# A change to a kernel

A Trainium2 kernel in raw Bass. Each change is traced through the code before it is run; then its result is given, and at the end why.

## The inputs

From the reference program:

~~~python
D_MODEL = 1024
BATCH = 1
SEQ = 256
DEPTH = 2
MIX_W = 512
N_BRANCH = 4
POOL_WINDOWS = (2, 4, 8, 16)
POOL_GROUPS = 4
POOL_GW = MIX_W // POOL_GROUPS
ATT_HEADS = 8
ATT_KV_HEADS = 2
HEAD_DIM = 64
ROPE_DIM = HEAD_DIM // 4
ROPE_THETA = 500000.0
IDX_HEADS = 8
IDX_DIM = 32
IDX_ROPE_DIM = IDX_DIM // 4
TOPK_MAX = 256
Q_BLOCK = 128
CONV_KERNEL = 31
SSM_HEADS = 8
SSM_HEAD_DIM = 64
SSM_GROUPS = 2
SSM_STATE = 64
SSM_CONV = 4
SSM_XBC = MIX_W + 2 * SSM_GROUPS * SSM_STATE
SSM_CHUNK = 128
D_FF = 2816
N_EXPERTS = 8
TOP_K = 2
D_FF_EXPERT = 3584
N_DENSE = (DEPTH + 1) // 2
N_MOE = DEPTH // 2
NORM_EPS = 1e-6
SPLIT_SIZES = (MIX_W, ATT_HEADS * HEAD_DIM, 2 * ATT_KV_HEADS * HEAD_DIM, IDX_HEADS * IDX_DIM, IDX_DIM, IDX_HEADS,
               2 * MIX_W, MIX_W, SSM_XBC, SSM_HEADS, N_BRANCH * D_MODEL)
IN_W = sum(SPLIT_SIZES)
kernel_name = 'hybrid_pool_dsa_conformer_ssd_moe'
~~~

The reference program's inputs, by name, type and shape:

~~~text
x: float32 [1, 256, 1024]
norm_mix: float32 [2, 1024]
w_in: float32 [2, 1024, 7984]
pool_w: float32 [2, 4, 128, 128]
pool_scale: float32 [2, 512]
conv_dw: float32 [2, 31, 512]
conv_b: float32 [2, 512]
conv_ln_g: float32 [2, 512]
conv_ln_b: float32 [2, 512]
ssm_conv_w: float32 [2, 4, 768]
ssm_conv_b: float32 [2, 768]
ssm_dt_bias: float32 [2, 8]
ssm_a_log: float32 [2, 8]
ssm_d: float32 [2, 8]
ssm_norm: float32 [2, 512]
w_br: float32 [2, 4, 512, 1024]
w_out: float32 [2, 1024, 1024]
norm_ffn: float32 [2, 1024]
ffn_w_gate: float32 [1, 1024, 2816]
ffn_w_up: float32 [1, 1024, 2816]
ffn_w_down: float32 [1, 2816, 1024]
moe_router: float32 [1, 1024, 8]
moe_w_gate: float32 [1, 8, 1024, 3584]
moe_w_up: float32 [1, 8, 1024, 3584]
moe_w_down: float32 [1, 8, 3584, 1024]
final_norm: float32 [1024]
~~~

## The kernel

This version passes the check below. Parts that the changes do not touch are left out, as marked.

~~~python
import numpy as np
import concourse.bass as bass
from concourse import mybir
from contextlib import ExitStack
D = 1024
T = 256
NB = T // 128
KT = D // 128
MIX = 512
MG = MIX // 128
F_DENSE = 2816
F_EXP = 3584
# ... lines 13 to 40 left out
CHUNKS = [("a", 2, "A"), ("gt", 2, "A"), ("kiwi", 2, "A"), ("kvqi", 2, "A"), ("q", 2, "A"), ("pool", 2, "A"),
# ... lines 42 to 44 left out
          ("g1h0", 2, "A"), ("g1h1", 2, "A"), ("br1h0", 1, "D"), ("br1h1", 1, "D"),
# ... lines 46 to 60 left out
for _n, _w in (("ident", 128), ("tri", 128), ("ones", 128), ("strict", 128), ("rotq", 128), ("roti", 128),
# ... lines 62 to 71 left out
    _c += _w
NPARAM = _c
A_P, A_YPAD, A_CACC, A_QK, A_IDX = 0, 2176, 3320, 4344, 5624
A_KI, A_V, A_UPAD, A_XBCP, A_XBC, A_Z, A_GATES = 6392, 6904, 7160, 8248, 9802, 11338, 12362
A_SCORE, A_MASK, A_MISC = 14410, 14794, 15178
A_END = 15178 + 400
A_RAW = 0
A_SG, A_HID = 3 * PANEL, 3 * PANEL + 1024
def build(nc, x_d, gains_d, consts_d, params_d, w_in, w_br, w_out, fg, fu, fd, mg, mu, md, out_d):
    f32, f32r, i32 = mybir.dt.float32, mybir.dt.float32r, mybir.dt.int32
    ALU, ACT, AX = mybir.AluOpType, mybir.ActivationFunctionType, mybir.AxisListType
    ctx = ExitStack()
    with ctx:
        def sb(name, shape, dt=f32):
            return ctx.enter_context(nc.sbuf_tensor(name, shape, dt))
        def sem(name):
            return ctx.enter_context(nc.semaphore(name))
        raw_ring = sb("raw_ring", [128, MRING * PANEL])
        hi_ring = sb("hi_ring", [128, HRING, PANEL], f32r)
        lo_ring = sb("lo_ring", [128, HRING, PANEL], f32r)
        x = sb("x", [128, NB, D])
        hT_hi = sb("hT_hi", [128, KT, T], f32r)
        hT_lo = sb("hT_lo", [128, KT, T], f32r)
        act_hi = sb("act_hi", [128, 2048], f32r)
        act_lo = sb("act_lo", [128, 2048], f32r)
        hid_hi = sb("hid_hi", [128, 2, STEP_F], f32r)
        hid_lo = sb("hid_lo", [128, 2, STEP_F], f32r)
        pick = sb("pick", [128, NB, 128], f32r)
        pickT = sb("pickT", [128, NB, 128], f32r)
        ident_r = sb("ident_r", [128, 128], f32r)
        rt_hi = sb("rt_hi", [128, 64], f32r)
        rt_lo = sb("rt_lo", [128, 64], f32r)
        consts = sb("consts", [128, NCONST])
        params = sb("params", [128, NPARAM])
        gain = sb("gain", [128, D])
        mrg = sb("mrg", [128, 2 * D])
        arena = sb("arena", [128, A_END])
        small = sb("small", [128, 64])
        meta = sb("meta", [1, 4], i32)
        pairs = [ctx.enter_context(nc.psum_tensor(f"pair{i}", [128, 1024], f32)) for i in range(2)]
        aux = ctx.enter_context(nc.psum_tensor("aux", [128, 2048], f32))
        def C(n):
            return consts[:, CONSTS[n][0]:CONSTS[n][0] + CONSTS[n][1]]
        def W(n, i=0, k=1):
            o = PARAMS[n][0]
            return params[:, o + i:o + i + k]
        def ar(o, n):
            return arena[:, o:o + n]
        def ar3(o, a, b):
            return arena[:, o:o + a * b].rearrange("p (a b) -> p a b", b=b)
        def raw(slot):
# ... lines 123 to 128 stand in the diff
        x_in, ident_in, const_in, param_in, gain_in, stored = sem("x_in"), sem("ident_in"), sem("const_in"), sem("param_in"), sem("gain_in"), sem("stored")
        hi_ready, lo_ready, panel_used = sem("hi_ready"), sem("lo_ready"), sem("panel_used")
        emptied = {"A": sem("emptied_by_act"), "D": sem("emptied_by_dve")}
        v_done, a_done = sem("v_done"), sem("a_done")
        names = ["squared", "meaned", "rooted", "normed", "turned", "hT_hi_done", "hT_lo_done",
                 "ki_turned", "ki_copied", "rotated", "roped", "k_swapped", "k_copied", "indexed", "relued", "scored",
                 "masked", "glued", "conved", "ln_summed", "centred", "ln_squared", "ln_varied", "ln_rooted",
                 "ln_scaled", "ln_sig", "pooled", "pool_mixed", "branch_f", "branch_hi", "branch_lo", "merged_done",
                 "merged_hi", "merged_lo", "logits_done", "logits_read", "negmax_done", "exped", "probs_done",
                 "probs_turned", "probs_copied", "attended", "att_copied", "xbc_sig", "xbc_done",
                 "dt_abs", "dt_exp", "dt_plus", "dt_ln", "dt_done", "a_exp", "xs_turned", "xd_done", "cb_done", "cbm_done",
                 "acol_done", "acol_read", "arow_done", "arow_read", "decay_exp", "mixm_done", "y_done", "y_read", "z_sig",
                 "gated", "rms_squared", "rms_summed", "rms_rooted", "merge_read", "out_read",
                 "gu_silu", "hid_done", "hid_hi_done", "hid_lo_done", "hid_turned", "down_done", "down_read",
                 "router_split", "routed_T", "routed_copied", "routed", "route_read", "route_exp", "masks_done", "counted", "tables_done", "pick_done",
                 "pick_turned", "pickT_done", "gathered", "hx_hi_done", "hx_lo_done", "oe_hi_done", "oe_lo_done",
                 "scattered", "x_added", "meta_done", "hN_hi_done", "hN_lo_done", "final_done", "ident_done", "pads_done",
                 "extra_done", "router_hi", "xbc_tap", "one_set", "z_done", "dense_added"]
        S = {n: sem(n) for n in names}
        block = ctx.enter_context(nc.Block())
        MIX_BASE = [0, MIX_PANELS + DENSE_PANELS]
        DENSE_BASE = MIX_PANELS
        EXP_BASE = MIX_BASE[1] + MIX_PANELS
        uses = [0] * FRING
        MSLOT = [[], []]
        DENSE_USE0, EXP_USE0 = None, None
        for L in range(2):
            for i in range(MIX_PANELS):
                s = i % MRING
                MSLOT[L].append((s, uses[s]))
                uses[s] += 1
            if L == 0:
                DENSE_USE0 = list(uses)
                for i in range(DENSE_PANELS):
                    uses[i % FRING] += 1
            else:
                EXP_USE0 = list(uses)
        MREADY = [{}, {}]
        last_user = {}
        def ev(L, name):
            who = CHUNKS[CH_INDEX[name]][2]
            n = sum(1 for c in CHUNKS[:CH_INDEX[name] + 1] if c[2] == who)
            return emptied[who], L * (N_EVA if who == "A" else N_EVD) + n
        def pair_of(name):
            return pairs[CH_INDEX[name] % 2]
        def used_after(L, name):
            return MIX_BASE[L] + CH_PANEL[name] + CHUNKS[CH_INDEX[name]][1]
        def pos_a(s):
            return 3 * s - 1 if not (isinstance(s, int) and s == 0) else 0
        def pos_d(s, n):
            return 3 * n - 1 if isinstance(s, int) and s == n - 1 else 3 * s + 4
# ... lines 180 to 297 left out
        def _(act):
# ... lines 299 to 303 left out
            def to_hi(p, slot, use, cols, h=None):
# ... lines 305 to 307 left out
                nc.scalar.activation(hi_ring[:, h, 0:cols], raw(slot)[:, 0:cols], ACT.Copy).then_inc(hi_ready, 1)
# ... lines 309 to 324 left out
            def norm_hi(n):
                for j in range(4):
                    act.wait_ge(S["turned"], 4 * n + j + 1)
                    nc.scalar.activation(hT_hi[:, 2 * j:2 * j + 2, :].rearrange("p k t -> p (k t)"),
                                         aux[:, j * 512:(j + 1) * 512], ACT.Copy).then_inc(S["hT_hi_done"], 1)
            def mixer(L):
# ... lines 331 to 341 left out
                def evac(out, in_, func=ACT.Copy, scale=1.0, last=False):
# ... lines 343 to 352 left out
                if L == 0:
                    act.wait_ge(ident_in, 16)
                    nc.scalar.activation(ident_r[:, :], C("ident"), ACT.Copy).then_inc(S["ident_done"], 1)
                after("a")
                evac(ar(A_P, 1024), pair_of("a")[:, :], last=True)
                after("gt")
                evac(ar(A_P + 1024, 1024), pair_of("gt")[:, :], ACT.Sigmoid, last=True)
                after("kiwi")
                g = pair_of("kiwi")
                for b in range(NB):
                    evac(ar3(A_KI + b * 128, 4, 32), g[:, b * 40:b * 40 + 32].unsqueeze(1).broadcast_to([128, 4, 32]))
# ... lines 364 to 372 left out
                evac(ar3(A_UPAD, 4, PPAD + T)[:, :, PPAD:], pair_of("pool")[:, :].rearrange("p (g t) -> p g t", t=T), last=True)
                act.wait_ge(S["ki_turned"], L + 1)
                nc.scalar.activation(ar(A_IDX + 512, 256), aux[:, 0:256], ACT.Copy).then_inc(S["ki_copied"], 1)
                after("xbc0")
                evac(ar3(A_XBCP, 6, SPAD + T)[:, 0:4, SPAD:], pair_of("xbc0")[:, :].rearrange("p (g t) -> p g t", t=T), last=True)
                after("xbc1")
                g = pair_of("xbc1")
                evac(ar3(A_XBCP, 6, SPAD + T)[:, 4:6, SPAD:], g[:, 0:512].rearrange("p (g t) -> p g t", t=T))
# ... lines 381 to 387 left out
                def branch_hi(i, src=A_UPAD):
                    nc.scalar.activation(act_hi[:, (i % 2) * 1024:(i % 2 + 1) * 1024], ar(src, 1024), ACT.Copy)\
                       .then_inc(S["branch_hi"], 1)
                def relu(b):
                    act.wait_ge(S["indexed"], 2 * L + b + 1)
                    if b == 0:
                        act.wait_ge(S["pooled"], L + 1)
                    else:
                        act.wait_ge(S["scored"], 2 * L + b)
                    w = 128 * (b + 1)
                    nc.scalar.activation(ar3(A_P, 8, w).rearrange("p (h j) w -> p j h w", j=4),
                                         aux[:, :].rearrange("p (j c) -> p j c", j=4)[:, :, 0:2 * w]
                                         .rearrange("p j (h w) -> p j h w", w=w), ACT.Relu).then_inc(S["relued"], 1)
                act.wait_ge(S["centred"], L + 1)
                nc.scalar.activation(ar(A_YPAD, 1024), ar(A_CACC, 1024), ACT.Square).then_inc(S["ln_squared"], 1)
                act.wait_ge(S["dt_abs"], L + 1)
                nc.scalar.activation(ar(A_MISC + 48, 16), ar(A_MISC + 48, 16), ACT.Exp, scale=-1.0).then_inc(S["dt_exp"], 1)
                nc.scalar.activation(ar(A_MISC + 112, 8), W("a_log", 0, 8), ACT.Exp).then_inc(S["a_exp"], 1)
                act.wait_ge(S["dt_plus"], L + 1)
                nc.scalar.activation(ar(A_MISC + 80, 16), ar(A_MISC + 64, 16), ACT.Ln).then_inc(S["dt_ln"], 1)
                after("z")
                evac(ar(A_Z, 1024), pair_of("z")[:, :], last=True)
                act.wait_ge(*ev(L, "lnvar"))
                nc.scalar.activation(ar(A_MISC + 128, T), ar(A_MISC + 128, T), ACT.Sqrt).then_inc(S["ln_rooted"], 1)
                hi_upto(CH_PANEL["g2h1"] + 1)
                act.wait_ge(S["ln_scaled"], L + 1)
                for g in range(MG):
                    ins = nc.scalar.activation(ar(A_YPAD + g * T, T), ar(A_CACC + g * T, T), ACT.Sigmoid,
                                               scale=W("ln_g", g), bias=W("ln_b", g))
                ins.then_inc(S["ln_sig"], 1)
                gate("g2h0")
                hi_upto(CH_PANEL["br2h1"])
                act.wait_ge(S["branch_f"], 2 * L + 1)
                branch_hi(0, A_CACC)
                act.wait_ge(S["k_swapped"], L + 1)
                nc.scalar.activation(ar(A_KI, 256), aux[:, 0:256], ACT.Copy).then_inc(S["k_copied"], 1)
                gate("g2h1")
                relu(0)
                act.wait_ge(S["pool_mixed"], L + 1)
                for g in range(MG):
                    ins = nc.scalar.activation(ar(A_UPAD + g * T, T), pair_of("pooly")[:, g * T:(g + 1) * T], ACT.Copy,
                                               scale=W("pool_scale", g))
                ins.then_inc(emptied["A"], 1)
                act.wait_ge(*ev(L, "pooly"))
                branch_hi(1)
                hi_upto(25)
                relu(1)
                hi_upto(26)
                def exps(u):
                    j, b = u % 4, u // 4
# ... lines 438 to 451 stand in the diff
                    nc.scalar.activation(ar(A_UPAD + j * T + b * 128, 128), aux[:, 1536 + j * 128:1664 + j * 128], ACT.Copy)\
                       .then_inc(S["att_copied"], 1)
                act.wait_ge(S["branch_lo"], 4 * L + 2)
                for u in range(8):
                    hi_upto(UNIT_PANEL + u + 2)
# ... lines 457 to 464 stand in the diff
                        gate("g0h1", "br2h1")
                    if u == 6:
                        gate("g1h0", "br0h0")
# ... lines 468 to 473 stand in the diff
                gate("g1h1", "br0h1")
                def decay(h):
                    act.wait_ge(S["arow_read"], 8 * L + h + 1)
                    e = A_YPAD + (h % 2) * 384
                    nc.scalar.activation(ar(e, 384), ar(e, 384), ACT.Exp).then_inc(S["decay_exp"], 1)
                for h in range(8):
                    if h % 2 == 0:
                        hi_upto(HEAD_PANEL + h // 2 + 3)
                    decay(h)
                gate("g3h0", "br1h0")
                hi_upto(CH_PANEL["br3h0"] + 1)
                act.wait_ge(S["gated"], L + 1)
                nc.scalar.activation(ar(A_P, 1024), ar(A_XBCP, 1024), ACT.Square).then_inc(S["rms_squared"], 1)
                act.wait_ge(*ev(L, "rmsum"))
                nc.scalar.activation(ar(A_MISC + 128, T), ar(A_MISC + 128, T), ACT.Sqrt).then_inc(S["rms_rooted"], 1)
                act.wait_ge(S["branch_f"], 2 * L + 2)
                branch_hi(3)
                gate("g3h1", "br1h1")
                hi_upto(CH_PANEL["out0"] + 1)
                for h in range(2):
                    hi_upto(CH_PANEL["out0"] + 2 + h)
                    act.wait_ge(*ev(L, f"br3h{h}"))
                    act.wait_ge(panel_used, used_after(L, f"br{BR_ORDER[2 + h]}h1"))
                    nc.scalar.activation(act_hi[:, h * 1024:(h + 1) * 1024], mrg[:, h * 1024:(h + 1) * 1024], ACT.Copy)\
                       .then_inc(S["merged_hi"], 1)
                hi_upto(MIX_PANELS)
            def ffn_stream(base, use0, n, silu, hid_hi_op, ahead=False, start=lambda: None, middle=lambda: None, last=lambda: None):
                def hi(c, i):
                    slot = c % FRING
                    to_hi(base + c + 6 * i, slot, use0(slot) + c // FRING + i, PANEL, (BASE_MOD[0] + c) % HRING)
                def step(s0, i):
                    silu(s0, i)
                    if s0 < n - 1:
                        hi(3 * s0 + 3, i)
                        if s0 == 1:
                            middle()
                        hid_hi_op(s0, i)
                        hi(3 * s0 + 4, i)
                        if s0 < n - 2:
                            hi(3 * s0 + 5, i)
                    else:
                        hi(3 * n - 1, i)
                        hid_hi_op(s0, i)
                        last()
                if not ahead:
                    hi(0, 0)
                    hi(1, 0)
                start()
                hi(2, 0)
                step(0, 0)
# ... lines 524 to 544 left out
            def dense_hid_hi(s0, i):
# ... lines 546 to 549 left out
                nc.scalar.activation(act_hi[:, o:o + 512], ar(A_HID + o, 512), ACT.Copy).then_inc(S["hid_hi_done"], 1)
# ... lines 551 to 554 left out
            nc.scalar.activation(rt_hi[:, :], W("router", 0, 64), ACT.Copy).then_inc(S["router_hi"], 1)
# ... lines 556 to 559 left out
            nc.scalar.activation(act_hi[:, :], mrg[:, :], ACT.Copy).then_inc(S["hN_hi_done"], 1)
            act.wait_ge(S["routed_T"], 1)
            nc.scalar.activation(arena[0:8, A_MISC:A_MISC + 256], aux[0:8, 1024:1280], ACT.Copy).then_inc(S["routed_copied"], 1)
            act.wait_ge(S["route_read"], 1)
            nc.scalar.activation(small[:, 12:14], small[:, 10:12], ACT.Exp).then_inc(S["route_exp"], 1)
            def hx_hi(j):
                act.wait_ge(S["gathered"], j + 1)
                nc.scalar.activation(hT_hi[:, 0:4, :].rearrange("p k t -> p (k t)"), aux[:, 1024:2048], ACT.Copy)\
                   .then_inc(S["hx_hi_done"], 1)
            def expert(j, first=False):
# ... lines 570 to 577 left out
                def hid_hi_op(s0, i):
# ... lines 579 to 581 left out
                    nc.scalar.activation(hid_hi[:, s0 % 2, :], pairs[s0 % 2][:, 512:512 + STEP_F], ACT.Copy)\
                       .then_inc(S["hid_hi_done"], 1)
                def pickT_copy():
                    act.wait_ge(S["pick_turned"], j + 1)
                    nc.scalar.activation(pickT[:, :, :].rearrange("p b t -> p (b t)"), aux[:, 1024:1280], ACT.Copy)\
# ... lines 587 to 589 left out
            def output_hi(j):
                act.wait_ge(panel_used, EXP_BASE + (j + 1) * EXP_PANELS)
                nc.scalar.activation(hT_hi[:, 4:8, :].rearrange("p k t -> p (k t)"), aux[:, 0:1024], ACT.Copy)\
# ... lines 593 to 611 left out
        def _(pe):
# ... lines 613 to 621 left out
            def norm(n):
                if n == 0:
                    pe.wait_ge(ident_in, 16)
                for b in range(NB):
                    pe.wait_ge(S["normed"], 2 * n + b + 1)
                    for k in range(KT):
                        ins = pe.transpose(aux[:, k * T + b * 128:k * T + (b + 1) * 128], hN[:, b, k * 128:(k + 1) * 128],
                                           C("ident"))
                        if b == NB - 1 and k % 2:
                            ins.then_inc(S["turned"], 1)
            def mixer(L):
# ... lines 633 to 653 left out
                def t_panel(name, kh, groups=4, width=512):
                    g = pair_of(name)
                    if kh == 0:
                        free(name)
                    if name == "a":
                        pe.wait_ge(S["hT_lo_done"], 8 * L + 2 * kh + 2)
                    def body(w):
                        for i in range(groups):
                            ins = t_block(g[:, i * T:(i + 1) * T], w, i * 128, kh, kh == 0 and i % 2 == 0)
                        if name == "xbc1":
                            for b in range(NB):
                                ins = n_block(g[:, 512 + b * 8:520 + b * 8], w, 256, 8, b, kh, kh == 0 and b == 0)
                        return ins
                    panel(width, body)
                def t_chunk(name, groups=4, width=512):
                    for kh in range(2):
                        t_panel(name, kh, groups, width)
# ... lines 671 to 693 left out
                for b in range(NB):
                    ins = pe.transpose(aux[:, b * 128:(b + 1) * 128], ar(A_KI + b * 128, 128), C("ident"))
# ... lines 696 to 701 left out
                for i in range(8):
                    src = ar(A_IDX + i * T, T) if i < 3 else ar(A_QK + (i - 3) * T, T)
                    ins = pe.matmul(aux[:, i * T:(i + 1) * T], C("roti") if i < 3 else C("rotq"), src, start=True, stop=True)
                ins.then_inc(S["rotated"], 1)
                t_chunk("xbc1", 2, 264)
                t_panel("z", 0)
                free("lnsum")
                pe.wait_ge(S["conved"], 4 * CONV_W * (L + 1))
                for g in range(MG):
                    ins = pe.matmul(pair_of("lnsum")[:, 0:T], C("ones"), ar(A_CACC + g * T, T), start=(g == 0), stop=(g == 3))
                ins.then_inc(S["ln_summed"], 1)
                t_panel("z", 1)
                free("lnvar")
                pe.wait_ge(S["ln_squared"], L + 1)
                for g in range(MG):
                    ins = pe.matmul(pair_of("lnvar")[:, 0:T], C("ones"), ar(A_YPAD + g * T, T), start=(g == 0), stop=(g == 3))
                ins.then_inc(S["ln_varied"], 1)
                t_chunk("g2h0")
                t_chunk("g2h1")
                pe.wait_ge(S["roped"], L + 1)
                pe.matmul(aux[:, 0:256], C("swap"), ar(A_QK + 1024, 256), start=True, stop=True).then_inc(S["k_swapped"], 1)
                def index(b):
                    w = 128 * (b + 1)
                    if b == 0:
                        pe.wait_ge(S["k_copied"], L + 1)
                    else:
                        pe.wait_ge(S["relued"], 2 * L + 1)
                    for h in range(8):
                        r = 32 * (h % 4)
                        ins = pe.matmul(aux[:, 512 * (h % 4) + (h // 4) * w:512 * (h % 4) + (h // 4 + 1) * w],
                                        arena[r:r + 32, A_IDX + (h // 4) * T + b * 128:A_IDX + (h // 4) * T + (b + 1) * 128],
                                        arena[r:r + 32, A_IDX + 512:A_IDX + 512 + w], start=True, stop=True)
                    ins.then_inc(S["indexed"], 1)
                index(0)
                free("pooly")
                pe.wait_ge(S["pooled"], L + 1)
                for g in range(MG):
                    o = A_UPAD + g * (PPAD + T) + PPAD
                    ins = pe.matmul(pair_of("pooly")[:, g * T:(g + 1) * T], W("pool_w", g * 128, 128), ar(o, T),
                                    start=True, stop=True)
                ins.then_inc(S["pool_mixed"], 1)
                def branch_panel(i, h):
                    name = f"br{BR_ORDER[i]}h{h}"
                    pe.wait_ge(S["branch_lo"], 4 * L + i + 1)
                    free(name)
                    def body(w):
                        for g in range(4):
                            for k in range(4):
                                o = (i % 2) * 1024 + k * T
                                ins = split_mm(pair_of(name)[:, g * T:(g + 1) * T],
                                               (w[0][:, k, g * 128:(g + 1) * 128], w[1][:, k, g * 128:(g + 1) * 128]),
                                               (act_hi[:, o:o + T], act_lo[:, o:o + T]), k == 0 and g % 2 == 0, k == 3)
                        return ins
                    panel(512, body)
                branch_panel(0, 0)
                index(1)
                branch_panel(0, 1)
                t_panel("g0h0", 0)
                def logits(u):
                    j, b = u % 4, u // 4
                    w = 128 * (b + 1)
                    pe.wait_ge(S["relued"], 2 * L + 2)
                    if u:
                        pe.wait_ge(S["logits_read"], 8 * L + u)
                    for r in range(2):
                        kv = j // 2
                        ko = A_QK + 1024 if kv == r else A_KI
                        ins = pe.matmul(aux[:, r * 512:r * 512 + w],
# ... lines 770 to 784 stand in the diff
                    o = 1536 + j * 128
# ... lines 786 to 792 stand in the diff
                          lambda: branch_panel(1, 0), lambda: branch_panel(1, 1),
                          lambda: t_panel("g1h0", 0), lambda: t_panel("g1h0", 1), lambda: t_panel("g1h1", 0)]
# ... lines 795 to 807 stand in the diff
                    bT, cT = A_XBC + 4 * T, A_XBC + 5 * T
                    pe.matmul(aux[:, o:o + 256], arena[r:r + 64, bT:bT + 128], arena[r:r + 64, cT:cT + 256], start=True, stop=True)
# ... lines 810 to 816 stand in the diff
                pe.matmul(aux[:, 0:8], C("tri"), da[:, 0, :], start=True, stop=True)
                pe.matmul(aux[:, 8:16], C("ones"), da[:, 0, :], start=True, stop=False)
                pe.matmul(aux[:, 8:16], C("tri"), da[:, 1, :], start=False, stop=True).then_inc(S["acol_done"], 1)
                def arows(g):
                    if g == 0:
                        pe.wait_ge(S["acol_read"], L + 1)
                    else:
                        pe.wait_ge(S["arow_read"], 8 * L + 4)
                    for i in range(4):
                        h = 4 * g + i
                        o = i * 256
                        pe.matmul(aux[:, o:o + 256], da[:, 0, h:h + 1].broadcast_to([128, 128]),
                                  consts[:, CONSTS["tri"][0]:CONSTS["tri"][0] + 256], start=True, stop=False)
                        ins = pe.matmul(aux[:, o + 128:o + 256], da[:, 1, h:h + 1].broadcast_to([128, 128]), C("tri"),
                                        start=False, stop=True)
                    ins.then_inc(S["arow_done"], 1)
                def yhead(h):
                    pe.wait_ge(S["mixm_done"], 8 * L + h + 1)
                    if h == 0:
                        pe.wait_ge(S["cbm_done"], L + 1)
                    r, o = 64 * (h % 2), 1024 + (h // 2) * 256
                    m = A_P + 1024 + (h % 2) * 384
                    pe.matmul(aux[r:r + 64, o:o + 256], ar(A_P + h * 64, 64), ar(m, 256), start=True, stop=False)
                    ins = pe.matmul(aux[r:r + 64, o + 128:o + 256], ar(A_P + 512 + h * 64, 64), ar(m + 256, 128),
                                    start=False, stop=True)
                    ins.then_inc(S["y_done"], 1)
                arows(0)
                beside = [lambda: branch_panel(2, 0), lambda: branch_panel(2, 1), lambda: t_panel("g3h0", 0),
                          lambda: t_panel("g3h0", 1)]
                for k in range(4):
                    beside[k]()
                    if k == 1:
                        arows(1)
                    yhead(2 * k)
                    yhead(2 * k + 1)
                t_panel("g3h1", 0)
                free("rmsum")
                pe.wait_ge(S["rms_squared"], L + 1)
                for g in range(MG):
                    ins = pe.matmul(pair_of("rmsum")[:, 0:T], C("ones"), ar(A_P + g * T, T), start=(g == 0), stop=(g == 3))
                ins.then_inc(S["rms_summed"], 1)
                t_panel("g3h1", 1)
                branch_panel(3, 0)
                branch_panel(3, 1)
                for h in range(2):
                    name = f"out{h}"
                    free(name)
                    for kh in range(2):
                        pe.wait_ge(S["merged_lo"], 2 * L + kh + 1)
                        def body(w):
                            for b in range(NB):
# ... lines 868 to 940 left out
            for b in range(NB):
                ins = pe.transpose(aux[:, b * 8:b * 8 + 8], arena[0:8, A_MISC + b * 128:A_MISC + (b + 1) * 128],
                                   consts[0:8, CONSTS["ident"][0]:CONSTS["ident"][0] + 8])
# ... lines 944 to 946 left out
            pe.matmul(aux[:, 512:520], C("strict"), m0, start=True, stop=True)
            pe.matmul(aux[:, 520:528], C("ones"), m0, start=True, stop=False)
            pe.matmul(aux[:, 520:528], C("strict"), m1, start=False, stop=True)
            pe.matmul(aux[:, 528:536], C("ones"), m0, start=True, stop=False)
            pe.matmul(aux[:, 528:536], C("ones"), m1, start=False, stop=True).then_inc(S["counted"], 1)
# ... lines 952 to 959 left out
            def expert(j, first=False):
# ... lines 961 to 973 left out
                def turn(s0, i):
                    pe.wait_ge(S["hid_done"], d0 + s0 + 2 * i + 1)
                    for k in range(2):
                        ins = pe.transpose(pairs[s0 % 2][:, 512 + k * 128:640 + k * 128],
                                           ar(A_HID + (s0 % 2) * 512 + k * 128, 128), C("ident"))
# ... lines 979 to 1034 left out
        def _(dve):
# ... lines 1036 to 1061 left out
            def mixer(L, add_dense=None):
# ... lines 1063 to 1075 left out
                upad = ar3(A_UPAD, 4, PPAD + T)
                ypad = ar3(A_YPAD, 4, CPAD + T)
                xpad = ar3(A_XBCP, 6, SPAD + T)
# ... lines 1079 to 1087 left out
                link(nc.vector.tensor_tensor(ypad[:, :, CPAD:], ar3(A_P, 4, T), ar3(A_P + 1024, 4, T), ALU.mult))
                c0 = 4 * CONV_W * L
                for t in range(CONV_W):
                    for g in range(MG):
                        i = t * MG + g
                        src = ypad[:, g, t:t + T]
                        dst = ar(A_CACC + g * T, T)
# ... lines 1095 to 1106 left out
                cacc = ar3(A_CACC, 4, T)
# ... lines 1108 to 1111 left out
                link(nc.vector.tensor_tensor(ar3(A_MISC + 16, 2, 8), ar3(A_MISC + 16, 2, 8),
# ... lines 1113 to 1117 left out
                for o, n, rot, cs, sn in ((A_IDX, 3, 0, "cosi", "sini"), (A_QK, 5, 3 * T, "cosq", "sinq")):
                    v = ar3(o, n, T)
                    r = ar3(A_P, n, T)
                    link(nc.vector.tensor_tensor(r, aux[:, rot:rot + n * T].rearrange("p (n t) -> p n t", t=T),
                                                 C(sn).unsqueeze(1).broadcast_to([128, n, T]), ALU.mult))
                    link(nc.vector.tensor_tensor(v, v, C(cs).unsqueeze(1).broadcast_to([128, n, T]), ALU.mult))
# ... lines 1124 to 1141 left out
                s1, s2 = ar3(A_P, 4, PPAD + T), ar3(A_P + 4 * (PPAD + T), 4, PPAD + T)
                link(nc.vector.memset(ar(A_P, 8 * (PPAD + T)).rearrange("p (g t) -> p g t", t=PPAD + T)[:, :, 0:PPAD], 0.0))
# ... lines 1144 to 1164 left out
                for g in range(MG):
                    ins = nc.vector.tensor_scalar(ar(A_CACC + g * T, T), ar(A_CACC + g * T, T), W("ln_g", g), W("ln_b", g),
                                                  ALU.mult, ALU.add)
                link(ins)
                nc.vector.tensor_tensor(ar(A_CACC, 1024), ar(A_CACC, 1024), ar(A_YPAD, 1024), ALU.mult).then_inc(S["branch_f"], 1)
# ... lines 1170 to 1187 left out
                def score(b):
# ... lines 1189 to 1192 left out
                    for h in range(8):
                        ins = nc.vector.scalar_tensor_tensor(sc, ar(A_P + h * w, w), ar(A_MISC + 8 * b + h, 1),
# ... lines 1195 to 1203 left out
                    for _ in range(rounds):
                        link(nc.vector.max(best, sc))
                        link(nc.vector.match_replace(sc, best, sc, TAKEN))
                def topk_mask(b):
                    w = 128 * (b + 1)
                    mask = ar(A_MASK + 128 * b, w)
                    link(nc.vector.tensor_scalar(mask, ar(A_SCORE + 128 * b, w), TAKEN, None, ALU.is_equal))
                    link(nc.vector.tensor_tensor(mask[:, w - 128:w], mask[:, w - 128:w], C("causal"), ALU.mult))
                    link(nc.vector.tensor_scalar(mask, mask, 1.0, -FAR, ALU.subtract, ALU.mult))
                branch_lo(0, A_CACC)
                lo_upto(24)
                branch_lo(1)
                score(0)
                take(0, 2)
                merge(0, 0)
                lo_upto(25)
                take(0, TOPK // 8 - 2)
                topk_mask(0)
                merge(0, 1)
                lo_upto(26)
                def dt_finish():
                    dve.wait_ge(S["dt_plus"], L + 1)
                    link(nc.vector.tensor_scalar(mi(384), mi(64), 1.0, None, ALU.subtract))
                    dve.wait_ge(S["dt_ln"], L + 1)
                    link(nc.vector.tensor_scalar(mi(64), mi(384), 0.0, None, ALU.is_equal))
                    nc.vector.tensor_tensor(mi(80), mi(80), mi(64), ALU.add)
                    link(nc.vector.tensor_tensor(mi(384), mi(384), mi(64), ALU.add))
                    link(nc.vector.reciprocal(mi(384), mi(384)))
                    link(nc.vector.tensor_tensor(mi(80), mi(80), mi(384), ALU.mult))
                    link(nc.vector.tensor_tensor(mi(80), mi(80), mi(48), ALU.mult))
                    link(nc.vector.scalar_tensor_tensor(mi(16), mi(16), 0.0, mi(80), ALU.max, ALU.add))
                    dve.wait_ge(S["a_exp"], L + 1)
                    nc.vector.scalar_tensor_tensor(ar3(A_MISC + 32, 2, 8), ar3(A_MISC + 16, 2, 8), -1.0,
                                                   mi(112, 8).unsqueeze(1).broadcast_to([128, 2, 8]), ALU.mult, ALU.mult)\
                      .then_inc(S["dt_done"], 1)
                taps = [(t, g) for t in range(SSM_W) for g in range(6)]
                def ssm_taps(k):
                    for _ in range(k):
                        t, g = taps.pop(0)
                        src, dst = xpad[:, g, t:t + T], ar(A_XBC + g * T, T)
                        i = t * 6 + g
                        if t == 0:
                            ins = nc.vector.tensor_scalar(dst, src, W("ssm_w", g * SSM_W), W("ssm_b", g), ALU.mult, ALU.add)
                        else:
                            dve.wait_ge(S["xbc_tap"], 24 * L + i - 5)
                            ins = nc.vector.scalar_tensor_tensor(dst, src, W("ssm_w", g * SSM_W + t), dst, ALU.mult, ALU.add)
                        ins.then_inc(S["xbc_tap"], 1)
                for u in range(8):
                    j, b = u % 4, u // 4
                    w = 128 * (b + 1)
                    lo_upto(UNIT_PANEL + u + 2)
                    dve.wait_ge(S["logits_done"], 8 * L + u + 1)
                    lg = ar3(A_CACC, 2, 256)[:, :, 0:w]
                    pr = ar3(A_CACC + 512, 2, 256)[:, :, 0:w]
                    nc.vector.scalar_tensor_tensor(lg, aux[:, 0:1024].rearrange("p (r c) -> p r c", r=2)[:, :, 0:w], 0.125,
                                                   ar(A_MASK + 128 * b, w).unsqueeze(1).broadcast_to([128, 2, w]),
                                                   ALU.mult, ALU.add).then_inc(S["logits_read"], 1)
                    dve.wait_ge(S["logits_read"], 8 * L + u + 1)
                    nc.vector.tensor_reduce(mi(96, 2), lg, AX.X, ALU.max, negate=True).then_inc(S["negmax_done"], 1)
                    if u < 6:
                        ssm_taps(4)
                    dve.wait_ge(S["exped"], 8 * L + u + 1)
                    link(nc.vector.reciprocal(mi(100, 2), mi(98, 2)))
                    nc.vector.tensor_tensor(pr, pr, mi(100, 2).unsqueeze(2).broadcast_to([128, 2, w]), ALU.mult)\
                      .then_inc(S["probs_done"], 1)
                    if u == 0:
                        score(1)
                    elif u < 4:
                        take(1, (3, 3, 2)[u - 1])
                        if u == 3:
                            topk_mask(1)
                    elif u < 6:
                        merge(1, u - 4)
                        if u == 5:
                            dt_finish()
                    elif u == 6:
                        dve.wait_ge(S["xbc_sig"], L + 1)
                        nc.vector.tensor_tensor(ar(A_XBC, 1536), ar(A_XBC, 1536), ar(A_P, 1536), ALU.mult).then_inc(S["xbc_done"], 1)
                lo_upto(HEAD_PANEL + 1)
                dve.wait_ge(S["xs_turned"], L + 1)
                for b in range(NB):
                    dst = ar3(A_P + b * 512, 8, 64)
                    ins = nc.vector.tensor_tensor(dst, aux[:, b * 512:(b + 1) * 512].rearrange("p (h d) -> p h d", d=64),
                                                  mi(16 + 8 * b, 8).unsqueeze(2).broadcast_to([128, 8, 64]), ALU.mult)
                ins.then_inc(S["xd_done"], 1)
                branch_lo(2)
                dve.wait_ge(S["cb_done"], L + 1)
                for g in range(2):
                    o, c = A_CACC + 384 * g, 1024 + 512 * g
                    nc.vector.tensor_tensor(ar(o, 128), aux[:, c:c + 128], C("tri"), ALU.mult)
                    nc.vector.tensor_copy(ar(o + 128, 128), aux[:, c + 128:c + 256])
                    ins = nc.vector.tensor_tensor(ar(o + 256, 128), aux[:, c + 256:c + 384], C("tri"), ALU.mult)
                ins.then_inc(S["cbm_done"], 1)
                dve.wait_ge(S["acol_done"], L + 1)
                nc.vector.tensor_copy(mi(64), aux[:, 0:16]).then_inc(S["acol_read"], 1)
                dve.wait_ge(S["acol_read"], L + 1)
                dve.wait_ge(S["cbm_done"], L + 1)
                def seg(h):
                    dve.wait_ge(S["arow_done"], 2 * L + h // 4 + 1)
                    if h >= 2:
                        dve.wait_ge(S["mixm_done"], 8 * L + h - 1)
                    e, o = A_YPAD + (h % 2) * 384, (h % 4) * 256
                    nc.vector.tensor_scalar(ar(e, 256), aux[:, o:o + 256], mi(64 + h, 1), 0.0, ALU.subtract, ALU.min)
                    nc.vector.tensor_scalar(ar(e + 256, 128), aux[:, o + 128:o + 256], mi(72 + h, 1), 0.0, ALU.subtract,
                                            ALU.min).then_inc(S["arow_read"], 1)
                def mixm(h):
                    dve.wait_ge(S["decay_exp"], 8 * L + h + 1)
                    if h >= 2:
                        dve.wait_ge(S["y_done"], 8 * L + h - 1)
                    e, q = A_YPAD + (h % 2) * 384, A_P + 1024 + (h % 2) * 384
                    nc.vector.tensor_tensor(ar(q, 384), ar(e, 384), ar(A_CACC + 384 * (h // 4), 384), ALU.mult)\
# ... lines 1315 to 1329 left out
                y = ar3(A_XBCP, 4, T)
# ... lines 1331 to 1434 left out
            mask, lgt, oh0, key, oh1, l2 = (ar3(R + 16 * k, 2, 8) for k in range(6))
            comb_t = ar3(R + 96, 2, SLOTS)
            pos_t = ar3(R + 96 + 2 * SLOTS, 2, SLOTS)
            p1 = ar3(R + 96 + 4 * SLOTS, 2, 8)
# ... lines 1439 to 1441 left out
            tmp = ar3(R + 224, 2, 8)
            rev = C("rev8").unsqueeze(1).broadcast_to([128, 2, 8])
            def make_pick(j):
                for b in range(NB):
                    ins = nc.vector.tensor_scalar(pick[:, b, :], C("iota"), arena[:, bass.ds(R + 96 + 2 * SLOTS + b * SLOTS + j, 1)],
# ... lines 1447 to 1481 left out
            for r in range(EXTRA):
# ... lines 1483 to 1491 left out
                link(nc.vector.tensor_tensor(tmp[:, 0, :], sel, C("iota8"), ALU.mult))
# ... lines 1493 to 1549 left out
def constants():
# ... lines 1551 to 1554 left out
    put("ident", np.eye(128))
# ... lines 1556 to 1589 left out
    for L in range(2):
# ... lines 1591 to 1609 left out
~~~

## The check

Each version is built for the chip and then run in the instruction-level simulator with its race detector on. The run must end, and the outputs must be finite and agree with the reference within bounds. A version can fail by a data race, a semaphore race, a deadlock, NaN or inf, wrong values, a read of memory that it has not written, or a refusal by the build. The simulator fills memory that was never written with NaN and refuses most reads of bytes that still belong to an earlier tile.

## Change 1, to the kernel above

~~~diff
--- before.py
+++ after.py
@@ -123,6 +123,8 @@
             if slot < MRING:
                 return raw_ring[:, slot * PANEL:(slot + 1) * PANEL]
             return arena[:, A_RAW + (slot - MRING) * PANEL:A_RAW + (slot - MRING + 1) * PANEL]
+        PROBS = (A_CACC + 512, A_P + 1536)
+        PROBS_T = (A_YPAD, A_YPAD + 512)
         hN = mrg[:, :].rearrange("p (b d) -> p b d", b=NB)
         merged = mrg[:, :].rearrange("p (g t) -> p g t", t=T)
         raw_in = [sem(f"raw_in{i}") for i in range(FRING)]
@@ -438,14 +440,16 @@
                     w = 128 * (b + 1)
                     act.wait_ge(S["negmax_done"], 8 * L + u + 1)
                     for r in range(2):
-                        ins = nc.scalar.activation(ar(A_CACC + 512 + r * 256, w), ar(A_CACC + r * 256, w), ACT.Exp,
+                        ins = nc.scalar.activation(ar(PROBS[u % 2] + r * 256, w), ar(A_CACC + r * 256, w), ACT.Exp,
                                                    bias=ar(A_MISC + 96 + r, 1), accum_out=ar(A_MISC + 98 + r, 1))
                     ins.then_inc(S["exped"], 1)
                 def probs_out(u):
                     j, b = u % 4, u // 4
                     act.wait_ge(S["probs_turned"], 8 * L + u + 1)
+                    if u > 1:
+                        act.wait_ge(S["attended"], 8 * L + u - 1)
                     n = 2 * (b + 1) * 128
-                    nc.scalar.activation(ar(A_YPAD, n), aux[:, 1024:1024 + n], ACT.Copy).then_inc(S["probs_copied"], 1)
+                    nc.scalar.activation(ar(PROBS_T[u % 2], n), aux[:, 1024:1024 + n], ACT.Copy).then_inc(S["probs_copied"], 1)
                 def att_out(u):
                     j, b = u % 4, u // 4
                     act.wait_ge(S["attended"], 8 * L + u + 1)
@@ -457,8 +461,9 @@
                     exps(u)
                     hi_upto(UNIT_PANEL + u + 3)
                     if u:
-                        att_out(u - 1)
-                    probs_out(u)
+                        probs_out(u - 1)
+                    if u > 1:
+                        att_out(u - 2)
                     if u == 0:
                         gate("g0h0", "br2h0")
                     if u == 2:
@@ -468,6 +473,8 @@
                         act.wait_ge(S["xbc_tap"], 24 * (L + 1))
                         nc.scalar.activation(ar(A_P, 1536), ar(A_XBC, 1536), ACT.Sigmoid).then_inc(S["xbc_sig"], 1)
                         nc.scalar.activation(ar(A_XBCP, 1024), ar(A_Z, 1024), ACT.Sigmoid).then_inc(S["z_sig"], 1)
+                probs_out(7)
+                att_out(6)
                 att_out(7)
                 act.wait_ge(S["att_copied"], 8 * (L + 1))
                 branch_hi(2)
@@ -770,15 +777,20 @@
                                         arena[64 * r:64 * r + 64, A_QK + j * T + b * 128:A_QK + j * T + (b + 1) * 128],
                                         arena[64 * r:64 * r + 64, ko:ko + w], start=True, stop=True)
                     ins.then_inc(S["logits_done"], 1)
+                def turn_probs(u):
+                    j, b = u % 4, u // 4
+                    nb = b + 1
+                    pe.wait_ge(S["probs_done"], 8 * L + u + 1)
+                    if u:
+                        pe.wait_ge(S["probs_copied"], 8 * L + u)
+                    for r in range(2):
+                        for s in range(nb):
+                            o = 1024 + (r * nb + s) * 128
+                            ins = pe.transpose(aux[:, o:o + 128], ar(PROBS[u % 2] + r * 256 + s * 128, 128), C("ident"))
+                    ins.then_inc(S["probs_turned"], 1)
                 def attend(u):
                     j, b = u % 4, u // 4
                     nb = b + 1
-                    pe.wait_ge(S["probs_done"], 8 * L + u + 1)
-                    for r in range(2):
-                        for s in range(nb):
-                            o = 1024 + (r * nb + s) * 128
-                            ins = pe.transpose(aux[:, o:o + 128], ar(A_CACC + 512 + r * 256 + s * 128, 128), C("ident"))
-                    ins.then_inc(S["probs_turned"], 1)
                     pe.wait_ge(S["probs_copied"], 8 * L + u + 1)
                     if b:
                         pe.wait_ge(S["att_copied"], 8 * L + j + 1)
@@ -786,7 +798,7 @@
                     for r in range(2):
                         for s in range(nb):
                             v = ar(A_V + s * 128 + (j // 2) * 64, 64)
-                            ins = pe.matmul(aux[64 * r:64 * r + 64, o:o + 128], v, ar(A_YPAD + (r * nb + s) * 128, 128),
+                            ins = pe.matmul(aux[64 * r:64 * r + 64, o:o + 128], v, ar(PROBS_T[u % 2] + (r * nb + s) * 128, 128),
                                             start=(s == 0), stop=(s == nb - 1))
                     ins.then_inc(S["attended"], 1)
                 beside = [lambda: t_panel("g0h0", 1), lambda: t_panel("g0h1", 0), lambda: t_panel("g0h1", 1),
@@ -795,13 +807,21 @@
                 for u in range(8):
                     logits(u)
                     beside[u]()
-                    attend(u)
+                    if u:
+                        turn_probs(u - 1)
+                    if u > 1:
+                        attend(u - 2)
                 pe.wait_ge(S["xbc_done"], L + 1)
+                pe.wait_ge(S["logits_read"], 8 * (L + 1))
                 for b in range(NB):
                     for g in range(MG):
                         ins = pe.transpose(aux[:, b * 512 + g * 128:b * 512 + (g + 1) * 128],
                                            ar(A_XBC + g * T + b * 128, 128), C("ident"))
                 ins.then_inc(S["xs_turned"], 1)
+                t_panel("g1h1", 1)
+                turn_probs(7)
+                attend(6)
+                attend(7)
                 pe.wait_ge(S["att_copied"], 8 * (L + 1))
                 for g in range(2):
                     r, o = 64 * g, 1024 + 512 * g
@@ -810,7 +830,6 @@
                     ins = pe.matmul(aux[:, o + 256:o + 384], arena[r:r + 64, bT + 128:bT + 256],
                                     arena[r:r + 64, cT + 128:cT + 256], start=True, stop=True)
                 ins.then_inc(S["cb_done"], 1)
-                t_panel("g1h1", 1)
                 da = ar3(A_MISC + 32, 2, 8)
                 pe.wait_ge(S["dt_done"], L + 1)
                 pe.wait_ge(S["xd_done"], L + 1)
~~~

### Trace

1. Hunks in order.
 - Hunk 1 names `PROBS = (A_CACC + 512, A_P + 1536)`, columns 3832..4343 and 1536..2047, and `PROBS_T = (A_YPAD, A_YPAD + 512)`, columns 2176..2687 and 2688..3199.
 - Hunk 2 (ACT): `exps` writes `PROBS[u % 2]`. `probs_out` writes `PROBS_T[u % 2]` and waits on `attended` for u > 1.
 - Hunk 3 (ACT): unit u now runs `probs_out(u - 1)`, then `att_out(u - 2)`.
 - Hunk 4 (ACT): a tail of `probs_out(7)`, `att_out(6)`, `att_out(7)`.
 - Hunk 5 (PE): `turn_probs` is split from `attend`, reads `PROBS[u % 2]`, writes `aux` columns 1024 up, and waits on `probs_done` and `probs_copied`.
 - Hunk 6 (PE): `attend` reads `PROBS_T[u % 2]`.
 - Hunk 7 (PE): the loop runs `turn_probs(u - 1)` and `attend(u - 2)`. A wait `logits_read` 8(L+1) precedes the x transposes; `t_panel("g1h1", 1)` moves up; a drain follows.
 - Hunk 8 (PE): the old `t_panel("g1h1", 1)` goes.
 - No hunk touches the DVE block.

2. Space and overlap of the names. `A_P` runs 0..2175, `A_YPAD` 2176..3319 and `A_CACC` 3320..4343, so all four ranges fit. No allocation grows.

3. Does `exps(1)` overwrite `A_P` columns 1536..2047 while `score(1)` reads them? `relu(1)` fills 8*256 = 2048 columns of `A_P`, and `score(1)` reads them all in DVE unit 0. `exps(1)` waits `negmax_done` 2. DVE produces that in unit 1, behind `score(1)` on its strict FIFO, and after a wait on that unit's own `logits_read`. The printed score operations chain through one accumulator; their links are partly left out, but the order by `negmax_done` stands. The unit 6 sigmoid writes only `ar(A_P, 1536)`, columns 0..1535, so it misses `PROBS[1]`.

4. Is `PROBS[u % 2]` free when `exps(u)` rewrites it? For u = 2, ACT's unit 1 ran `probs_out(0)`, which waited `probs_turned` 1, meaning `turn_probs(0)` finished. For u = 7, unit 6 ran `probs_out(5)`, waiting `probs_turned` 6. The ACT rewrite is ordered after the transposes.

5. Who normalises `PROBS[u % 2]` before PE reads it? DVE does, under this name:
`pr = ar3(A_CACC + 512, 2, 256)[:, :, 0:w]`
`nc.vector.tensor_tensor(pr, pr, mi(100, 2)...broadcast_to([128, 2, w]), ALU.mult).then_inc(S["probs_done"], 1)`.
There is no u in the address.
 - u = 0: `exps(0)` writes 3832 up, DVE scales the same columns, `probs_done` = 1. Consistent.
 - u = 1: `exps(1)` writes 1536 up. DVE scales 3832 up by the reciprocals of unit 1's sums, then `probs_done` = 2. `turn_probs(1)` reads 1536 up, which holds raw exponentials. Columns 3832 up are unit 0's probabilities, scaled a second time.
 - u = 7: the same on `PROBS[1]`, with unit 6's probabilities in the path of the DVE write.

6. Can that u = 1 DVE write meet `turn_probs(0)`'s read of 3832 up? PE order is `logits(0)`, `beside[0]`, `logits(1)`, `beside[1]`, `turn_probs(0)`. `turn_probs(0)` waits `probs_done` >= 1, met by unit 0. The DVE write of unit 1 needs `logits_done` 2, from `logits(1)`, which is before `turn_probs(0)` on PE. It also needs `exped` 2, from `exps(1)`. On ACT, `exps(1)` comes before `probs_out(0)`, which is the first ACT instruction to wait `probs_turned` 1. DVE's path to that write waits on nothing later than `exped` 2. So no printed edge leads from the transposes to the write; `lo_upto` is left out, and the panels it follows go with `logits(1)`'s neighbourhood rather than with the transposes. In the other direction, the transposes wait only for count 1, not 2. The read of PE and the write of DVE on the same SBUF columns are unordered. This is a data race, and it repeats at u = 3, 5, 7.

7. Would the values be right if the timing were kind? No. Odd units go to `attend` unnormalised, since nothing else scales `A_P + 1536`. Even units are at risk of a double scale. Wrong values are therefore certain on every schedule, if the run is let through to the comparison.

8. PSUM: `aux` spans four 2 KiB banks of 512 columns. `logits` uses columns 0..1023, `turn_probs` 1024..1535, `attend` 1536..2047. `turn_probs(u)` waits `probs_copied` 8L + u, so the third bank's ACT read is over. For the fourth bank, `attend(1)` waits `probs_copied` 2, set by `probs_out(1)` in ACT unit 2. `att_out(0)`, which reads columns 1536..1663, is issued on ACT after that `probs_out(1)`. `attend(1)` writes columns 1664..1791 of that bank. Its only `att_copied` wait is under `if b:`, and b = 0 here. In the earlier order `att_out(u - 1)` preceded `probs_out(u)`, so `probs_copied` covered it; that cover is gone. PE reaches `attend(1)` after `logits(3)` and `turn_probs(2)`; the latter waits `probs_done` 3, which follows `exps(2)`, also ahead of `att_out(0)`. Only the panel waits, whose helpers are left out, could separate the two. The Trainium skill's page on PSUM says a TensorE write and a ScalarE read on one bank and quadrant at once collide even at disjoint columns. This is a second, possible conflict.

9. Does anything wait for ever? `probs_out(2)` waits `attended` 1, given by `attend(0)` in PE unit 2, itself fed by `probs_out(0)` in ACT unit 1. The tail: `probs_out(7)` waits `probs_turned` 8 and `attended` 6; PE's unit 7 runs `attend(5)`, count 6, and `turn_probs(7)` comes before `attend(6)`. The x transposes wait `xbc_done`, from DVE unit 6, fed by ACT unit 6's sigmoid, and `logits_read` 8, from DVE unit 7, fed by `logits(7)` already issued. No printed cycle.

10. Late reuse: `mixm` writes `A_P` 1024..1791 and `seg` writes `A_YPAD` from 2176. Both depend on `arow_done`, issued on PE after the drain, whose matmuls end in order. `cbm` writes 3320..4087 after `cb_done`, also after `turn_probs(7)`. These close. The x transposes write banks one and two after `logits_read` 8, which closes too.

11. The new ping-pong reached ACT and PE but not the DVE normalisation. The unordered DVE write against the PE transposes is met in the first layer at unit 1, on any ordering analysis, and the bank sharing of step 8 points to the same class. Wrong values are certain but are seen only when outputs are compared at the end. With the race detector on, a data race is the forecast first failure.

Verdict before the run: it fails with a data race (chance of passing: 2 in 100).

### Result

The version failed with a data race.

~~~text
RaceCondition: Single-core race (core 0)
WRITE(arena) without proper synchronization with prior op READ(arena) which is PE instruction #1332, but this WRITE is only synchronized with PE instructions through #1283.
Prior Instruction I-3950 :  PE Matmult wait:S[probs_done]>=1 out=[dt.float32@aux_set+1024:[[2048, 128], [1, 128]]] in=[dt.float32@consts_set:[[2512, 128], [1, 128]], dt.float32@arena_set+3832:[[15578, 128], [1, 128]]] start_tensor_calc=True stop_tensor_calc=True is_transpose=True tile_size=(128, 128) tile_position=(0, 0) 
Current Instruction I-10149 : DVE TensorTensor wait:S[v_done]>=54 out=[dt.float32@arena_set+3832:[[15578, 128], [256, 2], [1, 128]]] in=[dt.float32@arena_set+3832:[[15578, 128], [256, 2], [1, 128]], dt.float32@arena_set+15278:[[15578, 128], [1, 2], [0, 128]]] op=AluOpType.mult  update:S[probs_done]++1
~~~

## Trying a fix

Step 5 names the line and step 6 the race: DVE's fixed `pr` at `arena` +3832 writes unit 1 there, while the PE transpose behind `probs_done` >= 1 reads it. `pr` must follow `PROBS[u % 2]`. Step 8's lost cover of `att_out(u - 1)` by `probs_copied` is mended too, by ACT order.

~~~diff
--- before.py
+++ after.py
@@ -461,8 +461,8 @@
                     exps(u)
                     hi_upto(UNIT_PANEL + u + 3)
+                    if u > 1:
+                        att_out(u - 2)
                     if u:
                         probs_out(u - 1)
-                    if u > 1:
-                        att_out(u - 2)
                     if u == 0:
                         gate("g0h0", "br2h0")
@@ -474,6 +474,6 @@
                         nc.scalar.activation(ar(A_P, 1536), ar(A_XBC, 1536), ACT.Sigmoid).then_inc(S["xbc_sig"], 1)
                         nc.scalar.activation(ar(A_XBCP, 1024), ar(A_Z, 1024), ACT.Sigmoid).then_inc(S["z_sig"], 1)
+                att_out(6)
                 probs_out(7)
-                att_out(6)
                 att_out(7)
                 act.wait_ge(S["att_copied"], 8 * (L + 1))
@@ -1274,5 +1274,5 @@
                     dve.wait_ge(S["logits_done"], 8 * L + u + 1)
                     lg = ar3(A_CACC, 2, 256)[:, :, 0:w]
-                    pr = ar3(A_CACC + 512, 2, 256)[:, :, 0:w]
+                    pr = ar3(PROBS[u % 2], 2, 256)[:, :, 0:w]
                     nc.vector.scalar_tensor_tensor(lg, aux[:, 0:1024].rearrange("p (r c) -> p r c", r=2)[:, :, 0:w], 0.125,
                                                    ar(A_MASK + 128 * b, w).unsqueeze(1).broadcast_to([128, 2, w]),
~~~

Each DVE rewrite of a half now follows `exps(u)`, which follows the transposes of unit u - 2, and odd units are normalised. `probs_copied` u + 1 again covers `att_out(u - 1)` before `attend(u)`. The swap adds no cycle: `att_out(u - 2)` needs only `attend(u - 2)`, fed by the preceding ACT unit. What remains is a left-out helper that uses `A_P` 1536..2047, or the panel order around the moved `t_panel("g1h1", 1)`; both look unlikely. Chance of passing: 86 in 100.

The patched version passed the check.

The run confirms the indexed `pr` together with the swapped ACT order; the patched version was not run on a chip. It cures the fault. The index and the swap were not tested apart, so the bank conflict of step 8 is argued from the code, not proven. The swap gives up an overlap: `probs_out(u)` now follows `attend(u - 1)`, so the copy into one half of `PROBS_T` no longer runs beside the matmuls on the other.

## Why change 1 failed

The rule is that an in-place update must use the index of the buffer that its producer filled, and it must be ordered after the earlier reads of the bytes it writes. Order alone would have ended this race but left the odd units unnormalised. In the kernel before the change, `probs_out(0)`, which waits `probs_turned` 1, preceded `exps(1)` on ACT, so `exped` 2 covered the read.

A chip would be harmed: the Trainium skill's architecture overview says engines run in parallel and synchronise only through semaphores.

The trace in hindsight. The forecast was right. Steps 5 and 6 decided it: no u in DVE's address, and no edge from `turn_probs(0)` to unit 1's multiply.

Step 6 leaned on the left-out `lo_upto`; the message shows DVE synchronised with PE only through #1283, which closes that doubt. Step 8 left the panel helpers open, and its bank conflict between `attend(1)` and `att_out(0)` was not run separately. The patched version does not have it: `att_out(0)` now precedes `probs_out(1)` on ACT, and `attend(1)` waits `probs_copied` 2. Step 7's wrong values were not run either.

To carry over. When one buffer becomes two alternating ones, check every engine that reads or writes it, in-place updates included, for the same index; then check whether delaying the consumer removed the wait that protected the old address.
